# A change to a kernel

A Trainium2 kernel in raw Bass. Each change is traced through the code before it is run; then its result is given, and at the end why.

## The inputs

From the reference program:

~~~python
D_MODEL = 1024
BATCH = 1
SEQ = 1024
DEPTH = 1
DEC_BATCH = 8
DEC_SEQ = 8
PAST_LEN = 8192
PAGE_SIZE = 128
N_META = 16
CHUNK = 64
CONV_W = 4
GDN_HEADS = 4
GDN_DK = 128
GDN_DV = 128
SSD_HEADS = 8
SSD_P = 64
SSD_N = 128
SSD_GROUPS = 2
GDN_QK = GDN_HEADS * GDN_DK
GDN_V = GDN_HEADS * GDN_DV
SSD_INNER = SSD_HEADS * SSD_P
SSD_BC = SSD_GROUPS * SSD_N
MIX_WIDTH = GDN_V + SSD_INNER
GDN_CONV_DIM = 2 * GDN_QK + GDN_V
SSD_CONV_DIM = SSD_INNER + 2 * SSD_BC
IN_DIM = GDN_CONV_DIM + GDN_V + 2 * GDN_HEADS + SSD_INNER + SSD_CONV_DIM + SSD_HEADS
N_EGROUPS = 4
E_PER_GROUP = 8
N_EXPERTS = N_EGROUPS * E_PER_GROUP
TOP_K = 2
D_EXPERT = D_MODEL // 2
MOE_BLOCK = 128
DEEPNORM_ALPHA = (2 * DEPTH) ** 0.25
DEEPNORM_BETA = (8 * DEPTH) ** -0.25
EPS = 1e-6
kernel_name = 'hymba_gdn_ssd_hmoe_step'
~~~

The reference program's inputs, by name, type and shape:

~~~text
x_prompt: float32 [1, 1024, 1024]
x_sample: float32 [8, 8, 1024]
state_gdn: float32 [1, 8, 4, 128, 128]
state_gdn_conv: float32 [1, 8, 3, 1536]
state_ssd: float32 [1, 8, 8, 64, 128]
state_ssd_conv: float32 [1, 8, 3, 1024]
meta_tokens: float32 [16, 1024]
w_in: float32 [1, 1024, 3600]
gdn_conv_w: float32 [1, 4, 1536]
gdn_a_log: float32 [1, 4]
gdn_dt_bias: float32 [1, 4]
gdn_norm_w: float32 [1, 128]
ssd_conv_w: float32 [1, 4, 1024]
ssd_conv_b: float32 [1, 1024]
ssd_a_log: float32 [1, 8]
ssd_dt_bias: float32 [1, 8]
ssd_d: float32 [1, 8]
ssd_norm_w: float32 [1, 512]
w_out: float32 [1, 1024, 1024]
ln1_g: float32 [1, 1024]
ln1_b: float32 [1, 1024]
router_g: float32 [1, 1024, 4]
router_e: float32 [1, 1024, 32]
w1: float32 [1, 32, 1024, 512]
w3: float32 [1, 32, 1024, 512]
w2: float32 [1, 32, 512, 1024]
ln2_g: float32 [1, 1024]
ln2_b: float32 [1, 1024]
~~~

## The kernel

This version passes the check below. Parts that the changes do not touch are left out, as marked.

~~~python
from contextlib import ExitStack
import numpy as np
import concourse.bass as bass
from concourse import mybir
F32 = mybir.dt.float32
I32 = mybir.dt.int32
ALU = mybir.AluOpType
ACT = mybir.ActivationFunctionType
AX = mybir.AxisListType.X
P = 128
D = 1024
KT = D // P
META, SEQ = 16, 1024
SB, SL = 8, 8
TP = META + SEQ
TS = SB * SL
T = TP + TS
T0 = TS + META
# ... lines 19 to 21 left out
GH, DK = 4, 128
SH, SP_, SN, SG = 8, 64, 128, 2
NH = GH + SH
CC = 20
CT = CC + KT
CW = 4
E, EG, EPG = 32, 4, 8
DE = 512
# ... lines 30 to 32 left out
EPS = 1e-6
# ... lines 34 to 39 stand in the diff
    "e_eo", "e_h3", "e_hT", "e_hT_ps", "e_hm", "e_out", "e_s", "e_xT", "e_xT_ps"), 1)
START.update({"e_eo": 2})
def n_of(t):
    return P if t else T0
def m_of(t):
    return P if t else TS
def col_of(t):
    return T0 + P * (t - 1) if t else 0
def row_of(t):
# ... lines 49 to 54 stand in the diff
    k, m = np.arange(n)[:, None], np.arange(n)[None, :]
    same = seq[:, None] == seq[None, :]
    out = [same & (k <= m), same & (k > m)]
    for level in range(LEVELS):
# ... lines 59 to 80 left out
def program(nc, a):
    ctx = ExitStack()
    with ctx:
        sem_names = {}
        starts = {}
        def sem(*names):
            for n in names:
                sem_names[n] = nc.alloc_semaphore(name=n)
                starts[n] = START.get(n.rstrip("01"), START.get(n, 0))
# ... lines 90 to 98 left out
        S = sem_names
        def sb(name, shape, dt=F32):
            return ctx.enter_context(nc.sbuf_tensor("sb_" + name, shape, dt))
        mask = sb("mask", [P, 2 + LEVELS, P])
        smask = sb("smask", [T0, 6, T0])
        ident = sb("ident", [P, P])
        ones = sb("ones", [P, P])
# ... lines 106 to 110 left out
        gam = sb("gam", [P, NTT, NH])
        gend = sb("gend", [P, NT, NH])
# ... lines 113 to 118 stand in the diff
        class Arena:
            def __init__(self, start=0):
                self.at = start
            def __call__(self, parts, *shape):
                n = int(np.prod(shape))
                flat = arena[0:parts, self.at:self.at + n]
                self.at += n
                assert self.at <= arena_bytes // 4, (self.at * 4, shape)
                if len(shape) == 1:
                    return flat
                names = "abcd"[:len(shape)]
                return flat.rearrange(f"p ({' '.join(names)}) -> p {' '.join(names)}",
                                      **{n_: s_ for n_, s_ in zip(names, shape)})
        bank = [ctx.enter_context(nc.psum_tensor(f"bank{i}", [P, 512], F32)) for i in range(8)]
        def bc(ap, *shape):
            return ap.unsqueeze(len(shape) - 1).broadcast_to(list(shape))
        def bc1(ap, *shape):
# ... lines 136 to 147 stand in the diff
        PADT = CW - 1 + TP
        SW = CW - 1 + SL
        raw = [A(P, PADT + SB * SW) for _ in range(NW)]
        acc = [A(P, T) for _ in range(NW)]
        sig = [A(P, T) for _ in range(NW)]
        convw = A(P, CC, CW)
# ... lines 154 to 160 stand in the diff
        sp = [A(P, NTT, NH) for _ in range(5)]
# ... lines 162 to 170 stand in the diff
            return t[:, PADT:].rearrange("p (b s) -> p b s", b=SB)[:, :, off:off + n]
        begin()
        with nc.Block() as block:
            @block.sync
            def _(e):
# ... lines 176 to 182 stand in the diff
                        e.wait_ge(S["p_raw"], n + 1)
# ... lines 184 to 192 stand in the diff
                e.dma_start(past, a["conv_past"]).then_inc(S["p_const"], 16)
# ... lines 194 to 200 left out
                e.dma_start(ident[:], a["c_ident"]).then_inc(S["p_const"], 16)
                load(2)
# ... lines 203 to 224 stand in the diff
                for k in range(KT):
                    e.dma_start(xT[:, k, :], a["xT"][:, k, :]).then_inc(S[f"p_x{k}"], 16)
# ... lines 227 to 273 left out
                e.activation(grt0, bank[6][0:NH, P:P + T0], ACT.Copy).then_inc(S["h_rc"], 1)
                sigmoid(2)
# ... lines 276 to 286 stand in the diff
                    r = n % NW
                    e.wait_ge(S[f"p_w{n % NV}"], 16 * (n // NV) + 16)
                    if n >= NW:
                        e.wait_ge(S["p_raw" if n - NW < CC else "p_silu"], n - NW + 1)
# ... lines 291 to 300 left out
                for t in range(NTT):
                    n, c0 = n_of(t), col_of(t)
# ... lines 303 to 316 left out
                e.matmul(bank[7][:, 32:32 + SB * NH], ones[0:TS, :], sgm.rearrange("p b c -> p (b c)"), start=True, stop=True).then_inc(S["h_gam"], 1)
                project(2)
# ... lines 319 to 325 stand in the diff
                e.memset(ones[:], 1.0).then_inc(S["p_ones"], 1)
# ... lines 327 to 339 left out
                    e.tensor_scalar(sample_part(raw[r], 0, CW - 1), past[:, n:n + 1, :, :].rearrange("p c b s -> p (c b) s"), 1.0, None, ALU.mult).then_inc(S["p_past"], 1)
# ... lines 341 to 357 left out
                    e.tensor_tensor(acc[r], acc[r], sig[r], ALU.mult).then_inc(S["p_silu"], 1)
# ... lines 359 to 403 left out
                e.tensor_tensor(coef[:, :, DTE:DTE + SH], coef[:, :, DT:DT + SH], coef[:, :, EREV + GH:EREV + NH], ALU.mult).then_inc(S["h_v"], 1)
                for n in range(2, CC):
                    if n + 1 < CC:
# ... lines 407 to 413 stand in the diff
        cv = [A(P, CT, P) for _ in range(2)]
# ... lines 415 to 418 left out
        x_tok = A(P, SH, SP_)
        b_tok = A(P, SG, SN)
        k_tok = A(P, GH, DK)
        xdt = A(P, SH, SP_)
        xdte = A(P, SH, SP_)
# ... lines 424 to 426 left out
        at = A(P, GH, P)
# ... lines 428 to 431 left out
        qkm = [A(P, GH, P) for _ in range(2)]
        cbd = A(P, SH, P)
        cbm = A(P, SG, P)
        u = A(P, GH, DK)
        on = A(P, GH, DK)
        y = A(P, 512)
# ... lines 438 to 446 stand in the diff
        F, qrc, rq = [[A(P, GH) for _ in range(2)] for _ in range(3)]
        yss, yse, ypw = [A(P, SG) for _ in range(3)]
# ... lines 449 to 451 left out
        ch = [A(P, SB, P) for _ in range(4)]
# ... lines 453 to 459 stand in the diff
            "qse", "cbm", "cbd", "xdt", "xdte", "xd",
            "lv_bt", "lv_ya", "lv_yb", "lv_ysa", "lv_ysb", "lv_za", "lv_zb", "lv_xa", "lv_xb", "lv_ta", "lv_tb", "lv_xta", "lv_xtb",
            "wt_ps", "wt", "u_ps", "u", "o_ps", "s_ps", "st", "oss", "qrc", "rq", "ots1", "ots2", "ote", "opw", "ogr", "og", "on",
# ... lines 463 to 470 stand in the diff
            return upto(t, levels_of) + level
        def lx(t, level):
            return upto(t, lambda s: levels_of(s) + 1) + 1 + level
        def lt(t, level):
            return upto(t, lambda s: levels_of(s) - 1) + level
        def mk(t):
# ... lines 477 to 482 stand in the diff
            @block.sync
            def _(e):
                def load_cv(t):
                    b = t % 2
# ... lines 487 to 495 stand in the diff
                        e.wait_ge(S["relu"], t)
                        e.dma_start(grow, a["d_gam"][NH * (t - 1):NH * t, :].unsqueeze(0).broadcast_to([P, NH, P])).then_inc(S["l_gr"], 16)
                    else:
                        e.dma_start(grow[:, :, 0:T0], a["d_gam0"].unsqueeze(0).broadcast_to([P, NH, T0])).then_inc(S["l_gr"], 16)
# ... lines 500 to 505 left out
                def store_x1(t):
                    b, m = t % 2, m_of(t)
                    e.wait_ge(S["x1"], t + 1)
                    for name in ("d_x1", "d_acc"):
                        e.dma_start(a[name][row_of(t):row_of(t) + m, :], res[b][0:m]).then_inc(S[f"x1_st{b}"], 16)
                load_cv(0)
# ... lines 512 to 531 stand in the diff
                        load_gam(i + 1)
# ... lines 533 to 541 left out
                e.dma_start(a["o_pssd"], Ht.rearrange("p h d -> p (h d)")).then_inc(S["p_out"], 16)
                e.wait_ge(S["p_out"], 32)
                e.wait_ge(S["z_st"], 16)
                for c in range(4):
                    e.wait_ge(S[f"ch_st{c}"], 32)
                e.wait_ge(S["x1_st0"], 32 * 5)
# ... lines 548 to 553 stand in the diff
                    for h in range(GH):
                        last = e.transpose(YA[0:n, h * P:(h + 1) * P], c[:, 4 + h, 0:n], ident[:])
# ... lines 556 to 559 left out
                def prep_b(i):
# ... lines 561 to 564 left out
                    for h in range(GH):
                        last = e.transpose(ZB[0:n, h * P:(h + 1) * P], c[:, 8 + h, 0:n], ident[:])
# ... lines 567 to 577 stand in the diff
                    if i >= 2:
                        e.wait_ge(S["res1"], i - 1)
# ... lines 580 to 589 stand in the diff
                def prep_d(i):
                    n = n_of(i)
# ... lines 592 to 660 left out
                def ssd_inner(i):
# ... lines 662 to 666 left out
                    for h in range(SH):
                        last = e.matmul(G1[0:m, h * SP_:(h + 1) * SP_], cbd[0:n, h, 0:m], xdt[0:n, h, :], start=True, stop=True)
                    last.then_inc(S["yin_ps"], 1)
# ... lines 670 to 675 stand in the diff
                def ssd_update(i):
                    e.wait_ge(S["y2"], i + 1)
                    e.wait_ge(S["xdte"], i + 1)
# ... lines 679 to 709 left out
                def out_project(p, lo, hi):
                    m = m_of(p)
                    for j in range(lo, hi):
                        half, k = j // KT, j % KT
# ... lines 714 to 719 stand in the diff
                                        start=(k == 0), stop=(k == KT - 1))
                        if k == KT - 1:
# ... lines 722 to 751 stand in the diff
                    for c in range(4):
                        e.wait_ge(S[f"ch_in{c}"], 32)
                        for b in range(SB):
# ... lines 755 to 760 stand in the diff
                    for h in range(GH):
# ... lines 762 to 800 stand in the diff
# ... lines 801 to 868 left out
            def _(e):
                def square(i):
                    e.wait_ge(S[f"l_cv{i % 2}"], uses(i))
                    if i:
                        e.wait_ge(S["cb_ps"], i)
                    n = n_of(i)
                    e.activation(q2[:, :, 0:n], cv[i % 2][:, 0:GH, 0:n], ACT.Square).then_inc(S["q2"], 1)
                def gap(i, lo, hi):
                    n = n_of(i)
                    if lo == 0:
                        e.wait_ge(S["l_gr"], 16 * (i + 1))
                        if i:
                            e.wait_ge(S["at"], i)
                            e.wait_ge(S["qkm"], i)
                            e.wait_ge(S["cbd"], i)
                    for h in range(lo, hi):
                        last = e.activation(dm[0:n, h, 0:n], grow[0:n, h, 0:n], ACT.Relu, bias=gam[0:n, i, h:h + 1], scale=-1.0)
                    if hi == NH:
                        last.then_inc(S["relu"], 1)
                def decay(i):
                    n = n_of(i)
                    e.wait_ge(S["relu"], i + 1)
                    e.activation(dm[0:n, :, 0:n], dm[0:n, :, 0:n], ACT.Exp, scale=-1.0).then_inc(S["dm"], 1)
                    if i:
                        e.wait_ge(S["qd"], i)
                    e.activation(eg[:, :, 0:n], grow[:, 0:GH, 0:n], ACT.Exp).then_inc(S["eg"], 1)
                def keys(i):
# ... lines 896 to 905 left out
                    e.activation(k_tok[0:n].rearrange("p h d -> p (h d)"), YA[0:n, :], ACT.Copy).then_inc(S["k_tok"], 1)
                def wt_copy(p):
# ... lines 908 to 919 stand in the diff
                    if i == 1:
                        e.wait_ge(S["ss_ps"], 4)
                    e.activation(b_tok[0:n].rearrange("p g d -> p (g d)"), G0[0:n, 0:256], ACT.Copy).then_inc(S["b_tok"], 1)
                def o_squares(p):
                    m = m_of(p)
                    e.wait_ge(S["o_ps"], p + 1)
# ... lines 926 to 932 stand in the diff
                    e.wait_ge(S["og"], p + 1)
# ... lines 934 to 940 stand in the diff
                    for bY, bZ, h0, s in HALF:
                        e.wait_ge(S[f"lv_y{s}"], cnt)
                        e.activation(ys[0:n, h0:h0 + 2, 0:n], heads(bY)[0:n, 0:2, 0:n], ACT.Copy).then_inc(S[f"lv_ys{s}"], 1)
# ... lines 944 to 964 left out
                def x1_copy(r, half):
# ... lines 966 to 969 left out
                    else:
                        e.wait_ge(S["z_st"], 16)
                    e.activation(x1T[:, 4 * half:4 * half + 4, 0:m], heads(D0)[:, :, 0:m], ACT.Copy).then_inc(S[f"x{s}"], 1)
                def mix_y(p):
                    m = m_of(p)
# ... lines 975 to 1002 stand in the diff
# ... lines 1003 to 1045 left out
            def _(e):
# ... lines 1047 to 1121 left out
                def scores_b(i):
# ... lines 1123 to 1125 left out
                    e.tensor_tensor(q_, q_, dm[0:n, 0:GH, 0:n], ALU.mult).then_inc(S["qkm"], 1)
                def values(i):
                    n = n_of(i)
# ... lines 1129 to 1142 stand in the diff
                    if i:
# ... lines 1144 to 1173 left out
                    e.scalar_tensor_tensor(og[0:m], opw[0:m], DK ** -0.5, rq[p % 2][0:m], ALU.mult, ALU.mult).then_inc(S["og"], 1)
# ... lines 1175 to 1211 left out
                def y_eps(i):
# ... lines 1213 to 1216 left out
                    e.tensor_scalar(yse[0:m], yss[0:m], 1.0 / 256, EPS, ALU.mult, ALU.add).then_inc(S["yse"], 1)
                def mix_o(p):
                    m = m_of(p)
# ... lines 1220 to 1232 stand in the diff
                        d = ch[c][:, 4 * s:4 * s + 4, :].rearrange("p b d -> p (b d)")
                        last = e.tensor_tensor(d, d, bk[s][:, :], ALU.add)
                    last.then_inc(S["ss_new"], 1)
                def sample_spread(c, src, q):
# ... lines 1237 to 1246 stand in the diff
                scores_b(0)
# ... lines 1248 to 1282 stand in the diff
                    first = p == 0
# ... lines 1284 to 1373 left out
                    e.tensor_tensor(xdte[0:n], x_tok[0:n], bc(coef[0:n, i, DTE:DTE + SH], n, SH, SP_), ALU.mult).then_inc(S["xdte"], 1)
# ... lines 1375 to 1457 left out
        A = Arena()
# ... lines 1459 to 1463 left out
        before = A(P, P)
# ... lines 1465 to 1488 left out
        with nc.Block() as block:
# ... lines 1490 to 1512 left out
            def _(e):
# ... lines 1514 to 1553 left out
                src, dst, s_ = 0, 1, 1
                while s_ < NTT:
                    e.tensor_copy(tot[dst][:, 0:s_, :], tot[src][:, 0:s_, :])
                    step(e.tensor_tensor(tot[dst][:, s_:, :], tot[src][:, s_:, :], tot[src][:, 0:NTT - s_, :], ALU.add))
                    src, dst, s_ = dst, src, 2 * s_
                count, nblk, end, first = row[0], row[1], row[2], row[3]
# ... lines 1560 to 1596 left out
        A = Arena()
# ... lines 1598 to 1611 left out
        with nc.Block() as block:
# ... lines 1613 to 1667 left out
            def _(e):
                last = last_block(e)
                def x_transpose(b):
                    e.wait_ge(S["e_x"], 16 * (b + 1))
                    e.wait_ge(S["e_xT"], b + 1)
                    for k in range(KT):
                        mm = e.transpose(bank[2 + k // 4][:, (k % 4) * P:(k % 4 + 1) * P], xg[:, k * P:(k + 1) * P], ident[:])
                    mm.then_inc(S["e_xT_ps"], 1)
                def up(b, w, bk, done, arrived):
                    e.wait_ge(S[arrived], 32 * (b + 1))
                    for k in range(KT):
                        mm = e.matmul(bank[bk][:], xgT[:, k, :], w[:, k, :], start=(k == 0), stop=(k == KT - 1))
                    mm.then_inc(S[done], 1)
                def h_transpose(b):
                    e.wait_ge(S["e_hm"], b + 2)
                    e.wait_ge(S["e_hT"], b + 1)
                    for k in range(DE // P):
                        mm = e.transpose(bank[4][:, k * P:(k + 1) * P], hm[:, k * P:(k + 1) * P], ident[:])
                    mm.then_inc(S["e_hT_ps"], 1)
                def down(b):
# ... lines 1688 to 1690 left out
                    for s in range(2):
                        for k in range(DE // P):
                            mm = e.matmul(bank[5 + s][:], hT[:, k, :], w2[:, k, s * 512:(s + 1) * 512], start=(k == 0), stop=(k == DE // P - 1))
# ... lines 1694 to 1775 left out
        A = Arena()
# ... lines 1777 to 1856 left out
def layouts(i):
# ... lines 1858 to 1867 left out
    cb = np.concatenate([np.zeros(1536, np.float32), f["ssd_conv_b"][0]])
    past = np.concatenate([f["state_gdn_conv"][0], f["state_ssd_conv"][0]], 2)
    out = {
# ... lines 1871 to 1878 left out
        "head_w": np.concatenate([np.tile(f["gdn_norm_w"][0], GH), f["ssd_norm_w"][0]]).reshape(KT, P).T,
# ... lines 1880 to 1908 left out
~~~

## The check

Each version is built for the chip and then run in the instruction-level simulator with its race detector on. The run must end, and the outputs must be finite and agree with the reference within bounds. A version can fail by a data race, a semaphore race, a deadlock, NaN or inf, wrong values, a read of memory that it has not written, or a refusal by the build. The simulator fills memory that was never written with NaN and refuses most reads of bytes that still belong to an earlier tile.

## Change 1, to the kernel above

~~~diff
--- before.py
+++ after.py
@@ -34,6 +34,10 @@
 NS = 3
 TN = T // NS
 LEVELS = 7
+C1 = CC + 2
+NSLOT = 4
+ZS = ((0, T0 + 2 * P), (T0 + 2 * P, T0 + 5 * P), (T0 + 5 * P, T))
+NZ = NS * (CT - C1)
 BETA, EGAM, EREV, NEG, DT, DTE = 0, 4, 16, 28, 32, 40
 NCF = 48
 START = dict.fromkeys((
@@ -49,6 +53,8 @@
     return TS + P * (t - 1) if t else 0
 def levels_of(t):
     return LEVELS - 1 if t else 3
+def channel(n):
+    return n if n < CC else CC + (n - CC + GH) % KT
 def upto(t, each):
     return sum(each(s) for s in range(t))
 def masks(n, seq):
@@ -113,6 +119,7 @@
         sgend = sb("sgend", [P, SB, NH])
         rlog = sb("rlog", [P, NTT, EG + E])
         lnrow = sb("lnrow", [P, 2, D])
+        hw = sb("hw", [P, KT])
         INC, GT, LV = 0, 1, 2
         arena_bytes = 184 * 1024
         arena = sb("arena", [P, arena_bytes // 4])
@@ -136,12 +143,15 @@
             return ap.unsqueeze(1).broadcast_to(list(shape))
         def heads(ap):
             return ap.rearrange("p (h n) -> p h n", n=P)
-        HI = Arena(arena_bytes // 4 - (KT * D + KT * (EG + E) + SH))
-        wo = HI(P, KT, D)
+        HIGH = arena_bytes // 4 - (NSLOT * KT * P + KT * T + KT * (EG + E) + SH)
+        HI = Arena(HIGH)
+        slot_at = HI.at
+        gw = [HI(P, KT, P) for _ in range(NSLOT)]
+        xw_at = HI.at
+        xT = HI(P, KT, T)
         wr = HI(P, KT, EG + E)
         srow = HI(P, SH)
         A = Arena()
-        xT = A(P, KT, T)
         NW = 2
         NV = 4
         wring = [A(P, KT, P) for _ in range(NV)]
@@ -154,7 +164,6 @@
         convb = A(P, CC)
         past = A(P, CC, SB, CW - 1)
         wsm = A(P, KT, 16)
-        hw = A(P, KT)
         hbias = A(P, NH)
         halog = A(P, NH)
         sm = A(P, NTT, 16)
@@ -162,9 +171,9 @@
         sgm = A(TS, SB, NH)
         grt = A(NT * NH, P)
         grt0 = A(NH, T0)
-        assert A.at <= arena_bytes // 4 - (KT * D + KT * (EG + E) + SH)
+        assert A.at <= HIGH
         sem("p_const", "p_tap", "p_ones", "h_mm", "h_cp", "h_v", "h_t", "h_a", "h_gam", "h_rows", "h_rc", "q_rows", "p_later",
-            "p_mm", "p_raw", "p_past", "p_conv", "p_sig", "p_silu", "p_wo")
+            "p_mm", "p_raw", "p_past", "p_conv", "p_sig", "p_silu")
         sem(*[f"p_x{k}" for k in range(KT)], *[f"p_w{v}" for v in range(NV)])
         sem(*[f"{n}{r}" for n in ("q_store", "q_state") for r in range(NW)])
         def sample_part(t, off, n):
@@ -176,7 +185,7 @@
                 def load(n):
                     if n >= NV:
                         e.wait_ge(S["p_mm"], n - NV + 1)
-                    e.dma_start(wring[n % NV], a["w_conv"][n]).then_inc(S[f"p_w{n % NV}"], 16)
+                    e.dma_start(wring[n % NV], a["w_conv"][channel(n)]).then_inc(S[f"p_w{n % NV}"], 16)
                 def store(n):
                     r = n % NW
                     if n < CC:
@@ -184,9 +193,10 @@
                         e.dma_start(a["o_pconv"][:, n:n + 1, :].rearrange("p c s -> p (c s)"), raw[r][:, TP:PADT]).then_inc(S[f"q_state{r}"], 16)
                         e.dma_start(a["o_sconv"][:, n:n + 1, :, :].rearrange("p c b s -> p (c b) s"), sample_part(raw[r], SL, CW - 1)).then_inc(S[f"q_state{r}"], 16)
                     e.wait_ge(S["p_silu"], n + 1)
-                    e.dma_start(a["d_conv"][:, :, n:n + 1, :].rearrange("t p c n -> p (t c) n"),
+                    ch = channel(n)
+                    e.dma_start(a["d_conv"][:, :, ch:ch + 1, :].rearrange("t p c n -> p (t c) n"),
                                 acc[r][:, T0:T].rearrange("p (t n) -> p t n", n=P)).then_inc(S[f"q_store{r}"], 16)
-                    e.dma_start(a["d_conv0"][:, n:n + 1, :].rearrange("p c n -> p (c n)"), acc[r][:, 0:T0]).then_inc(S[f"q_store{r}"], 16)
+                    e.dma_start(a["d_conv0"][:, ch:ch + 1, :].rearrange("p c n -> p (c n)"), acc[r][:, 0:T0]).then_inc(S[f"q_store{r}"], 16)
                 load(0)
                 e.dma_start(convw, a["conv_w"]).then_inc(S["p_const"], 16)
                 e.dma_start(convb, a["conv_b"]).then_inc(S["p_const"], 16)
@@ -203,22 +213,22 @@
                 load(3)
                 e.dma_start(lnrow[:], a["ln_rows"][:, 0:2, :]).then_inc(S["p_later"], 16)
                 e.dma_start(wr, a["w_router"]).then_inc(S["p_later"], 16)
-                e.dma_start(hw, a["head_w"]).then_inc(S["p_later"], 16)
+                e.dma_start(hw[:], a["head_w"]).then_inc(S["p_later"], 16)
                 e.dma_start(srow, a["ssd_d"]).then_inc(S["p_later"], 16)
-                for n in range(CT):
+                for n in range(C1):
                     store(n)
-                    if n + NV < CT:
+                    if n + NV < C1:
                         load(n + NV)
-                    if n < KT:
-                        e.dma_start(wo[:, n, :], a["w_out"][:, n, :]).then_inc(S["p_later"], 16)
+                    if n < NSLOT:
+                        e.dma_start(gw[n], a["w_conv"][channel(C1 + n)]).then_inc(S["p_later"], 16)
                     if n == KT:
                         e.wait_ge(S["h_rc"], 1)
                         e.dma_start(a["d_gam"], grt).then_inc(S["q_rows"], 16)
                         e.dma_start(a["d_gam0"], grt0).then_inc(S["q_rows"], 16)
-                e.wait_ge(S["p_later"], 16 * (4 + KT))
+                e.wait_ge(S["p_later"], 16 * (4 + NSLOT))
                 e.wait_ge(S["q_rows"], 32)
                 for r in range(NW):
-                    e.wait_ge(S[f"q_store{r}"], 32 * (CT // NW))
+                    e.wait_ge(S[f"q_store{r}"], 32 * (C1 // NW))
                     e.wait_ge(S[f"q_state{r}"], 32 * (CC // NW))
             @block.scalar
             def _(e):
@@ -276,11 +286,8 @@
                 for n in range(3, CC):
                     evict(n)
                     sigmoid(n)
-                for n in range(CC, CT):
+                for n in range(CC, C1):
                     gate(n)
-                    if n == CC:
-                        e.wait_ge(S["p_later"], 16 * (4 + KT))
-                    e.activation(wo[:, n - CC, :], wo[:, n - CC, :], ACT.Copy, scale=hw[:, n - CC:n - CC + 1])
             @block.tensor
             def _(e):
                 def project(n):
@@ -319,7 +326,7 @@
                 e.wait_ge(S["h_a"], 6)
                 e.transpose(bank[6][0:NA, 0:P], gam[:, 1:NTT, :].rearrange("p t c -> p (t c)"), ident[:])
                 e.transpose(bank[6][0:NH, P:P + T0], gam[0:T0, 0, :], ident[0:T0, 0:T0]).then_inc(S["h_rows"], 1)
-                for n in range(3, CT):
+                for n in range(3, C1):
                     project(n)
             @block.vector
             def _(e):
@@ -407,7 +414,7 @@
                         history(n + 1)
                     conv(n)
                     silu(n)
-                for n in range(CC, CT):
+                for n in range(CC, C1):
                     gate(n)
         next_stage()
         A = Arena()
@@ -438,9 +445,11 @@
         yn = A(P, 512)
         St = A(P, GH, DK)
         Ht = A(P, SH, SP_)
-        mixT = A(P, KT, P)
-        res = [A(P, D) for _ in range(2)]
-        x1T = A(P, KT, P)
+        B = Arena(slot_at)
+        mixT = B(P, KT, P)
+        res = [B(P, D) for _ in range(2)]
+        x1T = B(P, KT, P)
+        wo = Arena(xw_at)(P, KT, D)
         q2 = A(P, GH, P)
         sq = A(P, 512)
         kss, kse, krc, kno, qse, oss, ots, ote, opw, og = [A(P, GH) for _ in range(10)]
@@ -453,7 +462,8 @@
         spread = [A(TS, SB, P) for _ in range(2)]
         rs = A(P, GH, 2, T0)
         rh = A(P, GH, TS)
-        assert A.at <= arena_bytes // 4 - (KT * D + KT * (EG + E) + SH)
+        assert A.at <= HIGH
+        zb = [cv[1][:, CC:CT, :].rearrange("p c n -> p (c n)")[:, b * 384:(b + 1) * 384] for b in range(2)]
         YA, YB, ZA, ZB, G0, G1, D0, D1 = [bank[i][:, :] for i in range(8)]
         sem("q2", "eg", "relu", "dm", "qd", "kT_ps", "kk_ps", "qk_ps", "vT_ps", "cb_ps", "xT_ps", "bT_ps", "a0_ps",
             "ssk", "k_tok", "x_tok", "b_tok", "kse", "krc", "F", "kno", "kgn", "kd", "at", "a0", "x0", "xt0", "qkr", "qkm", "vt",
@@ -463,8 +473,9 @@
             "yst_ps", "yin_ps", "h_ps", "ht", "sz_ps", "y1", "y2", "y4", "y5", "yss", "yse", "ypw", "yn",
             "mx_ps", "mixo", "mixy", "out0_ps", "out1_ps", "res0", "res1", "bn", "mv", "mve", "lnp", "xg", "x1",
             "xa_ps", "xa", "xb_ps", "xb", "lg_ps", "rlog",
-            "m_zero", "z_st", "p_out", "s_out",
+            "m_zero", "m_rs", "z_st", "p_out", "s_out", "z_mm", "z_sg", "z_ev", "l_zb0", "l_za0", "l_zc1", "l_wo",
             "rs_ps", "rs", "rh_ps", "rh", "ss_m", "ss_ps", "ss_dec", "ss_new", "sm_ps")
+        sem("z_s0", "z_s1", "z_w0", "z_w1")
         sem("l_cv0", "l_cv1", "l_gr", "l_xr0", "l_xr1", "x1_st0", "x1_st1")
         sem(*[f"ch_in{c}" for c in range(4)], *[f"ch_st{c}" for c in range(4)])
         def lv(t, level):
@@ -477,6 +488,15 @@
             return mask[:] if t else smask[:]
         def uses(t):
             return 16 * (t // 2 + 1)
+        def stored(b, j):
+            return 16 * sum(1 + (s % NS == 0) for s in range(b, j, 2))
+        def bank_of(t, name):
+            return {"cb": (G1, D0), "x": (G0, D1), "o": (G0, D1)}[name][1 if t else 0]
+        def gates_in(e, t, name):
+            if t == 0:
+                e.wait_ge(S[name], 16)
+            if t == 1:
+                e.wait_ge(S["l_zc1"], 16)
         HALF = ((YA, ZA, 0, "a"), (YB, ZB, 2, "b"))
         begin()
         with nc.Block() as block:
@@ -487,9 +507,33 @@
                     if t >= 2:
                         e.wait_ge(S["mixo"], t - 1)
                         e.wait_ge(S["sz_ps"], t - 1)
-                    n = n_of(t)
+                    n, c = n_of(t), CC if t < 2 else CT
                     src = a["d_conv0"] if t == 0 else a["d_conv"][t - 1]
-                    e.dma_start(cv[b][:, :, 0:n], src).then_inc(S[f"l_cv{b}"], 16)
+                    e.dma_start(cv[b][:, 0:c, 0:n], src[:, 0:c, :]).then_inc(S[f"l_cv{b}"], 16)
+                def store_gate(j):
+                    n, (c0, c1), b = channel(C1 + j // NS), ZS[j % NS], j % 2
+                    e.wait_ge(S["z_ev"], j + 1)
+                    w = 0
+                    if c0 == 0:
+                        w = T0
+                        e.dma_start(a["d_conv0"][:, n:n + 1, :].rearrange("p c n -> p (c n)"), zb[b][:, 0:T0]).then_inc(S[f"z_s{b}"], 16)
+                    t0, t1 = (c0 + w - T0) // P, (c1 - T0) // P
+                    e.dma_start(a["d_conv"][t0:t1, :, n:n + 1, :].rearrange("t p c n -> p (t c) n"),
+                                zb[b][:, w:c1 - c0].rearrange("p (t n) -> p t n", n=P)).then_inc(S[f"z_s{b}"], 16)
+                def gates_stored(j):
+                    for b in range(2):
+                        e.wait_ge(S[f"z_s{b}"], stored(b, j))
+                def load_slot(m):
+                    e.wait_ge(S["z_mm"], NS * (m + 1))
+                    e.dma_start(gw[m], a["w_conv"][channel(C1 + NSLOT + m)]).then_inc(S[f"z_w{m}"], 16)
+                def swap_state(c):
+                    e.wait_ge(S["ss_new"], c + 1)
+                    e.dma_start(a["o_sssd"][c], ch[c]).then_inc(S[f"ch_st{c}"], 16)
+                    e.wait_ge(S[f"ch_st{c}"], 16)
+                    e.dma_start(ch[c], a["state_gdn"][c]).then_inc(S[f"ch_in{c}"], 16)
+                def store_state(c):
+                    e.wait_ge(S["ss_new"], 4 + c + 1)
+                    e.dma_start(a["o_sgdn"][c], ch[c]).then_inc(S[f"ch_st{c}"], 16)
                 def load_gam(t):
                     if t:
                         e.wait_ge(S["eg"], t)
@@ -512,20 +556,42 @@
                 load_gam(0)
                 for c in range(4):
                     e.dma_start(ch[c], a["state_ssd"][c]).then_inc(S[f"ch_in{c}"], 16)
-                load_gam(1)
                 load_cv(1)
+                for j in range(6):
+                    store_gate(j)
+                    if j == 0:
+                        load_gam(1)
+                    if j % NS == NS - 1:
+                        load_slot(j // NS)
+                gates_stored(6)
+                e.dma_start(cv[0][:, CC + GH:CT, 0:T0], a["d_conv0"][:, CC + GH:CT, :]).then_inc(S["l_zb0"], 16)
+                for j in range(6, 9):
+                    store_gate(j)
+                store_gate(9)
+                swap_state(0)
+                store_gate(10)
+                swap_state(1)
+                swap_state(2)
+                swap_state(3)
+                for j in range(11, 15):
+                    store_gate(j)
+                store_state(0)
+                store_gate(15)
+                store_state(1)
+                store_gate(16)
+                store_state(2)
+                store_gate(17)
+                e.wait_ge(S["z_mm"], NZ)
+                for k in range(KT):
+                    e.dma_start(wo[:, k, :], a["w_out"][:, k, :]).then_inc(S["l_wo"], 16)
+                gates_stored(NZ)
+                e.dma_start(cv[1][:, CC:CT, :], a["d_conv"][0][:, CC:CT, :]).then_inc(S["l_zc1"], 16)
+                e.dma_start(cv[0][:, CC:CC + GH, 0:T0], a["d_conv0"][:, CC:CC + GH, :]).then_inc(S["l_za0"], 16)
+                store_state(3)
                 load_xr(0)
                 e.wait_ge(S["m_zero"], 1)
                 e.dma_start(a["d_x1"][TO:TO + P, :].rearrange("p (s c) -> p s c", c=P),
                             x1T).then_inc(S["z_st"], 16)
-                for c in range(4):
-                    e.wait_ge(S["ss_new"], c + 1)
-                    e.dma_start(a["o_sssd"][c], ch[c]).then_inc(S[f"ch_st{c}"], 16)
-                    e.wait_ge(S[f"ch_st{c}"], 16)
-                    e.dma_start(ch[c], a["state_gdn"][c]).then_inc(S[f"ch_in{c}"], 16)
-                for c in range(4):
-                    e.wait_ge(S["ss_new"], 4 + c + 1)
-                    e.dma_start(a["o_sgdn"][c], ch[c]).then_inc(S[f"ch_st{c}"], 16)
                 load_xr(1)
                 for i in range(1, NTT + 2):
                     if i + 1 < NTT:
@@ -548,6 +614,20 @@
                 e.wait_ge(S["x1_st1"], 32 * 4)
             @block.tensor
             def _(e):
+                at_gate = [0]
+                def gate_part(count):
+                    for _ in range(count):
+                        j, k = divmod(at_gate[0], KT)
+                        m, (c0, c1) = j // NS, ZS[j % NS]
+                        if k == 0:
+                            if m >= NSLOT and j % NS == 0:
+                                e.wait_ge(S[f"z_w{m - NSLOT}"], 16)
+                            if j >= 2:
+                                e.wait_ge(S["z_ev"], j - 1)
+                        mm = e.matmul((D0, D1)[j % 2][:, 0:c1 - c0], gw[m % NSLOT][:, k, :], xT[:, k, c0:c1], start=(k == 0), stop=(k == KT - 1))
+                        if k == KT - 1:
+                            mm.then_inc(S["z_mm"], 1)
+                        at_gate[0] += 1
                 def prep_a(i):
                     n, c = n_of(i), cv[i % 2]
                     e.wait_ge(S[f"l_cv{i % 2}"], uses(i))
@@ -567,11 +647,14 @@
                     last.then_inc(S["vT_ps"], 1)
                     if i >= 2:
                         e.wait_ge(S["res0"], i - 1)
+                    if i == 1:
+                        e.wait_ge(S["z_ev"], NZ)
                     e.wait_ge(S["q2"], i + 1)
+                    bk = bank_of(i, "cb")
                     for g in range(SG):
-                        e.matmul(D0[0:n, g * P:g * P + n], c[:, 16 + g, 0:n], c[:, 18 + g, 0:n], start=True, stop=True)
+                        e.matmul(bk[0:n, g * P:g * P + n], c[:, 16 + g, 0:n], c[:, 18 + g, 0:n], start=True, stop=True)
                     for h in range(GH):
-                        last = e.matmul(D0[0:n, 256 + h:257 + h], q2[:, h, 0:n], ones[:, 0:1], start=True, stop=True)
+                        last = e.matmul(bk[0:n, 256 + h:257 + h], q2[:, h, 0:n], ones[:, 0:1], start=True, stop=True)
                     last.then_inc(S["cb_ps"], 1)
                 def prep_c(i):
                     n, c = n_of(i), cv[i % 2]
@@ -580,10 +663,13 @@
                     if i == 1:
                         e.wait_ge(S["on"], 1)
                     for h in range(GH):
-                        last = e.transpose(D1[0:n, h * P:(h + 1) * P], c[:, 12 + h, 0:n], ident[:])
+                        last = e.transpose(bank_of(i, "x")[0:n, h * P:(h + 1) * P], c[:, 12 + h, 0:n], ident[:])
                     last.then_inc(S["xT_ps"], 1)
                     if i >= 1:
                         e.wait_ge(S["wt"], i)
+                    else:
+                        gate_part(4)
+                        e.wait_ge(S["x_tok"], 1)
                     for g in range(SG):
                         last = e.transpose(G0[0:n, g * P:(g + 1) * P], c[:, 16 + g, 0:n], ident[:])
                     last.then_inc(S["bT_ps"], 1)
@@ -670,6 +756,7 @@
                 def ssd_gate(i):
                     m = m_of(i)
                     e.wait_ge(S["y1"], i + 1)
+                    gates_in(e, i, "l_zb0")
                     for k in range(4):
                         last = e.transpose(G0[0:m, k * P:(k + 1) * P], cv[i % 2][:, 24 + k, 0:m], ident[:])
                     last.then_inc(S["sz_ps"], 1)
@@ -714,6 +801,8 @@
                         if j == 0:
                             e.wait_ge(S["mixo"], p + 1)
                             e.wait_ge(S["mixy"], p + 1)
+                            if p == 0:
+                                e.wait_ge(S["l_wo"], 16 * KT)
                             if p >= 1:
                                 e.wait_ge(S["rlog"], p)
                         last = e.matmul((D0, D1)[half][0:m, :], mixT[:, k, 0:m], wo[:, k, half * 512:(half + 1) * 512],
@@ -722,30 +811,32 @@
                             last.then_inc(S[f"out{half}_ps"], 1)
                 def sample_ssd():
                     e.wait_ge(S["b_tok"], 1)
+                    e.wait_ge(S["cbm"], 1)
+                    e.wait_ge(S["qse"], 1)
                     for c in range(4):
                         e.wait_ge(S[f"ch_in{c}"], 16)
                         for b in range(SB):
                             last = e.matmul(G1[:, c * TS + b * SL:c * TS + b * SL + SL], ch[c][:, b, :], cv[0][:, 18 + c // 2, b * SL:b * SL + SL], start=True, stop=True)
                     last.then_inc(S["rh_ps"], 1)
+                    gate_part(8)
                     e.wait_ge(S["rh"], 1)
                     for c in range(4):
                         last = e.transpose(G0[0:TS, c * P:(c + 1) * P], rh[:, c, :], ident[:])
                     last.then_inc(S["yst_ps"], 1)
                     ssd_inner(0)
+                    gate_part(8)
                     ssd_gate(0)
                     ssd_update(0)
                     for c in range(4):
                         e.wait_ge(S["ss_m"], c + 1)
-                        if c:
-                            e.wait_ge(S["ss_new"], c)
-                        else:
-                            e.wait_ge(S["x_tok"], 1)
-                            e.wait_ge(S["cbm"], 1)
-                            e.wait_ge(S["qse"], 1)
+                        if c >= 2:
+                            e.wait_ge(S["ss_new"], c - 1)
                         for s in range(2):
-                            last = e.matmul((D0, D1)[s][:, :], b_tok[0:TS, c // 2, :],
+                            last = e.matmul(((YA, YB), (ZA, ZB))[c % 2][s][:, :], b_tok[0:TS, c // 2, :],
                                             spread[c % 2][:, 4 * s:4 * s + 4, :].rearrange("p b d -> p (b d)"), start=True, stop=True)
                         last.then_inc(S["ss_ps"], 1)
+                        if c in (0, 2):
+                            gate_part(8)
                 def sample_gdn():
                     e.wait_ge(S["wt"], 1)
                     e.wait_ge(S["qd"], 1)
@@ -755,6 +846,7 @@
                             last = e.matmul(G0.rearrange("p (h t s) -> p h t s", h=GH, t=2)[:, c, :, b * SL:b * SL + SL], ch[c][:, b, :],
                                             qw[:, :, c, b * SL:b * SL + SL], start=True, stop=True)
                     last.then_inc(S["rs_ps"], 1)
+                    gate_part(8)
                     e.wait_ge(S["rs"], 1)
                     e.wait_ge(S["vt"], 1)
                     e.wait_ge(S["ht"], 1)
@@ -762,39 +854,50 @@
                         e.matmul(G1[0:T0, h * P:(h + 1) * P], XT[0:T0, h, 0:T0], vt[0][0:T0, h, :], start=True, stop=False)
                         last = e.matmul(G1[0:T0, h * P:(h + 1) * P], rs[:, h, 1, :], ident[:], start=False, stop=True)
                     last.then_inc(S["u_ps"], 1)
+                    gate_part(8)
                     e.wait_ge(S["u"], 1)
                     e.wait_ge(S["qkm"], 1)
-                    e.wait_ge(S["ss_new"], 4)
                     for h in range(GH):
-                        e.matmul(D1[0:TS, h * P:(h + 1) * P], rs[:, h, 0, 0:TS], ident[:], start=True, stop=False)
-                        last = e.matmul(D1[0:TS, h * P:(h + 1) * P], qkm[0][0:T0, h, 0:TS], u[0:T0, h, :], start=False, stop=True)
+                        e.matmul(G0[0:TS, h * P:(h + 1) * P], rs[:, h, 0, 0:TS], ident[:], start=True, stop=False)
+                        last = e.matmul(G0[0:TS, h * P:(h + 1) * P], qkm[0][0:T0, h, 0:TS], u[0:T0, h, :], start=False, stop=True)
                     last.then_inc(S["o_ps"], 1)
                     e.wait_ge(S["kd"], 1)
                     for h in range(GH):
                         last = e.matmul(G1[:, h * P:(h + 1) * P], kd[0][TS:T0, h, :], u[TS:T0, h, :], start=True, stop=True)
                     last.then_inc(S["s_ps"], 1)
+                    gate_part(8)
                     for c in range(4):
                         e.wait_ge(S["ss_m"], 4 + c + 1)
-                        if c >= 2:
-                            e.wait_ge(S["ss_new"], 4 + c - 1)
+                        e.wait_ge(S["ss_new"], 4 + c - 1)
                         for s in range(2):
                             last = e.matmul(((YA, YB), (ZA, ZB))[c % 2][s][:, :], kd[0][0:TS, c, :],
                                             spread[c % 2][:, 4 * s:4 * s + 4, :].rearrange("p b d -> p (b d)"), start=True, stop=True)
                         last.then_inc(S["ss_ps"], 1)
-                e.wait_ge(S["m_zero"], 1)
+                        if c < 3:
+                            gate_part(8)
+                e.wait_ge(S["m_rs"], 1)
+                gate_part(8)
                 prep_a(0)
+                gate_part(4)
                 prep_b(0)
+                gate_part(4)
                 prep_c(0)
+                gate_part(4)
                 prep_d(0)
+                gate_part(4)
                 for level in range(1, levels_of(0) + 1):
                     if level == 1:
                         e.wait_ge(S["k_tok"], 1)
                     level_y(0, level)
+                    gate_part(4)
                     level_z(0, level)
+                    gate_part(4 if level < levels_of(0) else 8)
                 sample_ssd()
                 e.wait_ge(S["y5"], 1)
                 wt_product(0)
+                gate_part(8)
                 sample_gdn()
+                assert at_gate[0] == NZ * KT
                 e.wait_ge(S["ss_new"], 8)
                 for i in range(1, NTT + 2):
                     p, r = i - 1, i - 2
@@ -908,12 +1011,18 @@
                     n = n_of(p)
                     e.wait_ge(S["wt_ps"], p + 1)
                     e.activation(qw[:, 1, :, 0:n], heads(G0)[:, :, 0:n], ACT.Copy).then_inc(S["wt"], 1)
+                def gate_sigmoid(j):
+                    c0, c1 = ZS[j % NS]
+                    e.wait_ge(S["z_mm"], j + 1)
+                    if j >= 2:
+                        e.wait_ge(S[f"z_s{j % 2}"], stored(j % 2, j))
+                    e.activation(zb[j % 2][:, 0:c1 - c0], (D0, D1)[j % 2][:, 0:c1 - c0], ACT.Sigmoid).then_inc(S["z_sg"], 1)
                 def tokens(i):
                     n = n_of(i)
                     e.wait_ge(S["xT_ps"], i + 1)
                     if i:
                         e.wait_ge(S["y4"], i)
-                    e.activation(x_tok[0:n].rearrange("p h d -> p (h d)"), D1[0:n, :], ACT.Copy).then_inc(S["x_tok"], 1)
+                    e.activation(x_tok[0:n].rearrange("p h d -> p (h d)"), bank_of(i, "x")[0:n, :], ACT.Copy).then_inc(S["x_tok"], 1)
                     e.wait_ge(S["bT_ps"], i + 1)
                     if i:
                         e.wait_ge(S["h_ps"], i)
@@ -926,7 +1035,7 @@
                     if p:
                         e.wait_ge(S["ots1"], p)
                     for h in range(GH):
-                        last = e.activation(sq[0:m, h * P:(h + 1) * P], D1[0:m, h * P:(h + 1) * P], ACT.Square, accum_out=oss[0:m, h:h + 1])
+                        last = e.activation(sq[0:m, h * P:(h + 1) * P], bank_of(p, "o")[0:m, h * P:(h + 1) * P], ACT.Square, accum_out=oss[0:m, h:h + 1])
                     last.then_inc(S["oss"], 1)
                 def o_normal(p):
                     m = m_of(p)
@@ -934,7 +1043,7 @@
                     if p:
                         e.wait_ge(S["mx_ps"], p)
                     for h in range(GH):
-                        last = e.activation(on[0:m, h, :], D1[0:m, h * P:(h + 1) * P], ACT.Copy, scale=og[0:m, h:h + 1])
+                        last = e.activation(on[0:m, h, :], bank_of(p, "o")[0:m, h * P:(h + 1) * P], ACT.Copy, scale=og[0:m, h:h + 1])
                     last.then_inc(S["on"], 1)
                 def level_y(i, level):
                     n, cnt = n_of(i), lv(i, level)
@@ -975,28 +1084,45 @@
                     e.wait_ge(S["mx_ps"], p + 1)
                     if p:
                         e.wait_ge(S["out1_ps"], p)
-                    e.activation(mixT[:, 4:8, 0:m], heads(G1)[:, :, 0:m], ACT.Copy).then_inc(S["mixy"], 1)
+                    for k in range(4):
+                        last = e.activation(mixT[:, 4 + k, 0:m], G1[:, k * P:k * P + m], ACT.Copy, scale=hw[:, 4 + k:5 + k])
+                    last.then_inc(S["mixy"], 1)
                 square(0)
                 gap(0, 0, NH)
                 decay(0)
+                gate_sigmoid(0)
                 keys(0)
+                gate_sigmoid(1)
                 tokens(0)
+                gate_sigmoid(2)
                 for level in range(1, levels_of(0) + 1):
                     level_y(0, level)
                     if level >= 2:
                         level_t(0, level - 1)
+                    gate_sigmoid(2 + level)
+                gate_sigmoid(6)
                 e.wait_ge(S["rh_ps"], 1)
                 e.activation(rh.rearrange("p c s -> p (c s)"), G1[:, 0:GH * TS], ACT.Copy).then_inc(S["rh"], 1)
+                gate_sigmoid(7)
+                gate_sigmoid(8)
                 y_squares(0)
                 y_normal(0)
+                gate_sigmoid(9)
+                gate_sigmoid(10)
                 wt_copy(0)
+                gate_sigmoid(11)
                 e.wait_ge(S["rs_ps"], 1)
                 e.activation(rs.rearrange("p h t s -> p (h t) s")[:, :, 0:TS], G0.rearrange("p (a s) -> p a s", s=TS), ACT.Copy).then_inc(S["rs"], 1)
-                gap(1, 0, NH)
-                decay(1)
+                gate_sigmoid(12)
+                gate_sigmoid(13)
                 o_squares(0)
                 o_normal(0)
+                gate_sigmoid(14)
+                gap(1, 0, NH)
                 square(1)
+                for j in range(15, NZ):
+                    gate_sigmoid(j)
+                decay(1)
                 for i in range(1, NTT + 2):
                     p, r = i - 1, i - 2
                     prep, post, tail = i < NTT, p < NTT, 0 <= r
@@ -1129,14 +1255,23 @@
                     e.wait_ge(S["vT_ps"], i + 1)
                     e.wait_ge(S["kno"], i + 1)
                     e.tensor_tensor(vt[i % 2][0:n], ZB[0:n, :].rearrange("p (h d) -> p h d", h=GH), bc(kno[0:n], n, GH, DK), ALU.mult).then_inc(S["vt"], 1)
+                def gate_mul(j):
+                    c0, c1 = ZS[j % NS]
+                    n, z = channel(C1 + j // NS) - CC, zb[j % 2][:, 0:c1 - c0]
+                    e.wait_ge(S["z_sg"], j + 1)
+                    bk = (D0, D1)[j % 2][:, 0:c1 - c0]
+                    if n < GH:
+                        e.scalar_tensor_tensor(z, bk, hw[:, n:n + 1], z, ALU.mult, ALU.mult).then_inc(S["z_ev"], 1)
+                    else:
+                        e.tensor_tensor(z, bk, z, ALU.mult).then_inc(S["z_ev"], 1)
                 def cb_mask(i):
-                    n = n_of(i)
+                    n, bk = n_of(i), bank_of(i, "cb")
                     e.wait_ge(S["cb_ps"], i + 1)
                     if i:
                         e.wait_ge(S["cbd"], i)
                         e.wait_ge(S["rq"], i)
-                    e.tensor_tensor(cbm[0:n, :, 0:n], heads(D0[:, 0:256])[0:n, :, 0:n], bc1(mk(i)[0:n, INC, 0:n], n, SG, n), ALU.mult).then_inc(S["cbm"], 1)
-                    e.tensor_scalar(qse[0:n], D0[0:n, 256:260], EPS, None, ALU.add).then_inc(S["qse"], 1)
+                    e.tensor_tensor(cbm[0:n, :, 0:n], heads(bk[:, 0:256])[0:n, :, 0:n], bc1(mk(i)[0:n, INC, 0:n], n, SG, n), ALU.mult).then_inc(S["cbm"], 1)
+                    e.tensor_scalar(qse[0:n], bk[0:n, 256:260], EPS, None, ALU.add).then_inc(S["qse"], 1)
                 def cb_decay(i):
                     n = n_of(i)
                     e.wait_ge(S["cbm"], i + 1)
@@ -1220,13 +1355,14 @@
                     e.wait_ge(S["mx_ps"], p + 1)
                     if p:
                         e.wait_ge(S["out1_ps"], p)
+                    gates_in(e, p, "l_za0")
                     e.tensor_tensor(mixT[:, 0:4, 0:m], heads(G0)[:, :, 0:m], cv[p % 2][:, CC:CC + 4, 0:m], ALU.mult).then_inc(S["mixo"], 1)
                 def logits(r):
                     m = m_of(r)
                     e.wait_ge(S["lg_ps"], r + 1)
                     e.tensor_copy(rlog[0:m, r, :], D0[0:m, 0:EG + E]).then_inc(S["rlog"], 1)
-                def sample_state(c, hs, both):
-                    bk = (D0, D1) if both else ((YA, YB), (ZA, ZB))[c % 2]
+                def sample_state(c, hs):
+                    bk = ((YA, YB), (ZA, ZB))[c % 2]
                     e.wait_ge(S["ss_ps"], hs + c + 1)
                     e.wait_ge(S["ss_dec"], hs + c + 1)
                     for s in range(2):
@@ -1237,10 +1373,11 @@
                     if q >= 2:
                         e.wait_ge(S["ss_ps"], q - 1)
                     e.tensor_tensor(spread[c % 2], bc1(src, TS, SB, P), bc(seqcol[:], TS, SB, P), ALU.mult).then_inc(S["ss_m"], 1)
-                e.memset(rs, 0.0)
-                e.memset(x1T, 0.0).then_inc(S["m_zero"], 1)
+                e.memset(rs, 0.0).then_inc(S["m_rs"], 1)
+                gate_mul(0)
                 scales(0)
                 lower(0)
+                gate_mul(1)
                 begin_x(0)
                 begin_xt(0)
                 scores_a(0)
@@ -1248,35 +1385,53 @@
                 values(0)
                 cb_mask(0)
                 q_recip(0)
+                gate_mul(2)
                 cb_decay(0)
                 for level in range(1, levels_of(0) + 1):
+                    gate_mul(2 + level)
                     level_x(0, level)
+                gate_mul(6)
+                e.wait_ge(S["xdte"], 1)
+                sample_spread(0, xdte[0:TS, 0:2, :].rearrange("p h d -> p (h d)"), 0)
+                sample_spread(1, xdte[0:TS, 2:4, :].rearrange("p h d -> p (h d)"), 1)
+                gate_mul(7)
                 y_sum(0)
                 y_direct(0)
+                gate_mul(8)
                 y_gate(0)
                 e.wait_ge(S["h_ps"], 1)
                 e.tensor_copy(Ht.rearrange("p h d -> p (h d)"), G1[:, :]).then_inc(S["ht"], 1)
                 y_eps(0)
-                e.wait_ge(S["xdte"], 1)
-                for c in range(4):
-                    sample_spread(c, xdte[0:TS, 2 * c:2 * c + 2, :].rearrange("p h d -> p (h d)"), c)
-                    if c:
-                        sample_state(c - 1, 0, True)
-                sample_state(3, 0, True)
+                sample_state(0, 0)
+                gate_mul(9)
+                sample_spread(2, xdte[0:TS, 4:6, :].rearrange("p h d -> p (h d)"), 2)
+                sample_state(1, 0)
+                sample_spread(3, xdte[0:TS, 6:8, :].rearrange("p h d -> p (h d)"), 3)
+                gate_mul(10)
+                sample_state(2, 0)
+                sample_state(3, 0)
+                gate_mul(11)
+                gate_mul(12)
                 u_scale(0)
+                gate_mul(13)
                 e.wait_ge(S["u"], 1)
                 sample_spread(0, u[0:TS, 0, :], 4)
                 sample_spread(1, u[0:TS, 1, :], 5)
                 e.wait_ge(S["s_ps"], 1)
                 e.tensor_copy(St.rearrange("p h d -> p (h d)"), G1[:, :]).then_inc(S["st"], 1)
                 o_scale_a(0)
-                sample_state(0, 4, False)
+                gate_mul(14)
+                sample_state(0, 4)
                 sample_spread(2, u[0:TS, 2, :], 6)
                 o_scale_b(0)
-                sample_state(1, 4, False)
+                gate_mul(15)
+                sample_state(1, 4)
                 sample_spread(3, u[0:TS, 3, :], 7)
-                sample_state(2, 4, False)
-                sample_state(3, 4, False)
+                gate_mul(16)
+                sample_state(2, 4)
+                gate_mul(17)
+                e.memset(x1T, 0.0).then_inc(S["m_zero"], 1)
+                sample_state(3, 4)
                 for i in range(1, NTT + 2):
                     p, r = i - 1, i - 2
                     prep, post, tail = i < NTT, p < NTT, 0 <= r
~~~

### Trace

1. Hunks in order.
- Constants: C1=22, NSLOT=4, ZS, NZ=3*(28-22)=18. `channel` permutes the gate channels.
- `hw` leaves the arena. HI now holds gw, xT, wr and srow.
- Stage 1 projects only 22 columns. It preloads gw and no longer loads or scales wo.
- Stage 2: mixT, res and x1T overlay gw, wo overlays xT, and zb lies in cv[1]. Semaphores z_mm, z_sg, z_ev, z_s0, z_s1, z_w0, z_w1, l_z*, l_wo and m_rs are new.
- Sync stores the gates, reloads the slots, and interleaves the state swaps.
- TensorE: `gate_part` uses D0/D1. The t=0 products move to G1/G0, and the sample updates move to YA..ZB.
- ScalarE: `gate_sigmoid`, with hw applied in `mix_y`. VectorE: `gate_mul`, `gates_in`, and a new order.

2. Space. T=1104, so HIGH = 47104-(4096+8832+288+8) = 33880 words. B takes 1024+2048+1024 = 4096, exactly the four slots. wo takes 8192 of xT's 8832. The old limit was 38616; it drops by 4736 while A loses 4096, so 640 words of slack are needed. Stage 2 arrays are partly left out, so that total cannot be formed. Stage 1 loses 8840 and fits.

3. Channels. n=20..27 maps to 24,25,26,27,20,21,22,23. Stage 1 makes 24 and 25; stage 2 makes 26,27,20..23. The old code scaled rows of wo by hw. Now `if n < GH` multiplies gates 20..23 by hw 0..3, and `mix_y` scales rows 4..7. The product is the same.
The ZS widths are 336, 384, 384. Part 0 stores T0=80 columns and then blocks 0..2; the others store blocks 2..5 and 5..8. Two zb of 384 fit the 1024 columns of cv[1][20:28], and `load_cv(1)` fills only channels 0:20.

4. Stage 1 counts. p_later gets lnrow, wr, hw, srow and 4 slots = 16*8, as waited. q_store gets 32*11 per ring entry. The gw preloads are therefore complete before stage 2.

5. Gate store counters. `stored(b, j)` counts two DMAs for each part 0. For j=2 it gives 32, from two DMAs of j=0. For j=6 each parity gives 64. The next DMA on that semaphore needs z_ev of the next same-parity gate, so each wait needs the full sum. The Trainium skill page "DMA: Bandwidth & Descriptors" warns about two in-flight DMAs filling an intermediate count; these waits ask for all issued increments. Closed.

6. Overlays. x1T is memset after `gate_mul(17)`, behind z_mm 18. wo loads follow `e.wait_ge(S["z_mm"], NZ)`, and the first out_project waits l_wo 128. gw[0] is reloaded after z_mm 3, and m=4 waits z_w0. gw[1] is reloaded after z_mm 6, with z_w1 at m=5. cv[0] gates wait l_zb0 and l_za0; cv[1] gates wait l_zc1, which is issued after all zb stores. Closed.

7. PSUM moves. x in G0 is read under x_tok before the b transposes. cb in G1 is read under cbm/qse before `sample_ssd` writes G1. For o in G0, rs was already waited. SSD updates c=2 and 3 wait ss_new 1 and 2. GDN c=0 reuses YA, last read by SSD state 2, and waits ss_new 3. D0 at i=1 waits z_ev 18. For the first YA write, ss_m comes from VectorE after level_x. No conflict in the printed lines.

8. TensorE gate progress:
- j0 is complete before prep_a, j1 after prep_b, j2 after prep_c.
- j3, j4, j5 complete inside levels 1, 2, 3; j6 after level_z(3).
- j7 follows rh_ps, j8 ssd_inner, j9 SSD c=0, j10 SSD c=2, j11 wt_product.
- j12 follows rs_ps, j13 u_ps, j14 s_ps; j15, j16, j17 follow GDN c=0,1,2.
The total is 18*8 = 144, as asserted.

9. Does a cycle appear early? j2 waits z_ev 1; `gate_mul(0)` needs only sigmoid 0, after decay(0). Level 2's y needs level_x(0,1), behind gate_mul(3); sigmoid 3 follows level_y(0,1) on ScalarE. These run. In the middle, j8 needs z_ev 7, from gate_mul(6) after level_x 3. Sigmoid 9 follows y_normal(0), whose inputs precede gate_mul(9). Running too.
Sync: store_gate(10) precedes swap_state(1..3), and all four SSD updates come before gate_mul(11). j12's sigmoid needs store 10. Closed.

10. Late part, around j=14. ScalarE order is `gate_sigmoid(13)`, `o_squares(0)`, `o_normal(0)`, `gate_sigmoid(14)`. `o_normal` begins with `e.wait_ge(S["og"], p + 1)`, so sigmoid 14 cannot issue before og reaches 1.
VectorE order is `o_scale_a(0)`, `gate_mul(14)`, `sample_state(0, 4)`, `sample_spread(2, ...)`, `o_scale_b(0)`. `gate_mul(14)` waits `e.wait_ge(S["z_sg"], j + 1)` = 15, which only sigmoid 14 supplies.
Which half posts og? The line is `e.scalar_tensor_tensor(og..., opw..., DK ** -0.5, rq...).then_inc(S["og"], 1)`; its def line is left out. It consumes opw, the last of the chain oss, ots, ote, opw, so it belongs at the end of the two-part scale, which is `o_scale_b`. Then ScalarE waits for og, behind VectorE's gate_mul(14), while VectorE waits for sigmoid 14, behind `o_normal(0)`. Each queue is in order, per the Trainium skill's PSUM page ("strict FIFO"), so neither moves. Before the change nothing between the two halves waited on ScalarE past o_normal.

11. Could anything free it? z_sg is posted only by `gate_sigmoid`, and values 1..14 come from j=0..13. TensorE has z_mm 15 already. Only og inside `o_scale_a` would avoid the cycle, and that split would leave the second half nothing that `o_normal` needs.

12. Remainder: gates 15..17 have sigmoid and mul after both halves, and the sync stores follow the same order. `gap(1)` needs at, qkm and cbd, posted earlier. No further fault.

13. Weighing. Spaces, counters and overlays close as far as printed. The one fault is the ScalarE/VectorE cycle at j=14. It holds on every schedule if og is posted by `o_scale_b`, as the dataflow indicates; the def line is unseen, so some doubt stays. The forecast is a deadlock.

Verdict before the run: it deadlocks (chance of passing: 30 in 100).

### Result

The version deadlocked.

~~~text
DeadlockException: Deadlock detected!
simulate(): machine quiescent with 42 timeline(s) still parked — deadlock:
  core 0 I-1657: parked on SemWait { wait: SyncWait { sync_type: semaphore, id: 205, ant_name: Some("z_ev"), wait_mode: sem_ge_imm, wait_value: Some(15), wait_reg: None }, receive_overhead_ns: 0 }
  core 0 I-2189: parked on SemWait { wait: SyncWait { sync_type: semaphore, id: 205, ant_name: Some("z_ev"), wait_mode: sem_ge_imm, wait_value: Some(15), wait_reg: None }, receive_overhead_ns: 29 }
  core 0 I-4461: parked on SemWait { wait: SyncWait { sync_type: semaphore, id: 164, ant_name: Some("og"), wait_mode: sem_ge_imm, wait_value: Some(1), wait_reg: None }, receive_overhead_ns: 8 }
[cut]
~~~

## Trying a fix

Step 10 found this cycle: `og` is parked at 1 in `o_normal(0)`, and `z_ev` at 15 fits `store_gate(14)` and TensorE's j=16. The message is cut before any `z_sg` line. Sigmoid 14 must issue before `o_normal(0)`; moving it keeps VectorE's order.

~~~diff
--- before.py
+++ after.py
@@ -1117,6 +1117,6 @@
                 gate_sigmoid(13)
                 o_squares(0)
+                gate_sigmoid(14)
                 o_normal(0)
-                gate_sigmoid(14)
                 gap(1, 0, NH)
                 square(1)
~~~

Sigmoid 14 needs z_mm 15, posted after s_ps, and the store of gate 12; neither needs og. gate_mul(14) then runs, the GDN c=0 update follows, and o_scale_b(0) likely posts og. Gates 15 to 17 find their matmuls, stores and states in order. No count or space changes. The risk is a race or wrong value in the later tiles, or a left-out wait, that the deadlock hid. Chance of passing: 77 in 100.

The patched version passed the check.

The run confirms that the one reordering ends the cycle; the patched version was not run on a chip. It cures the fault: every wait and the whole change stay, and `o_normal(0)` only gives up its place ahead of gate 14. "Sigmoid 14 must issue before `o_normal(0)`" is too strong: `gate_mul(14)` could likely go after `o_scale_b(0)` instead. That `o_scale_b` posts `og` was inferred from the dataflow of the printed `og` line, because its def line is left out.

## Why change 1 failed

The deciding rule is in the code, each engine's program order against its semaphore waits, with the Trainium skill's "PSUM — Partial Sum Buffer" page stating strict FIFO for ScalarE and VectorE. Before the change VectorE had no gate product between the two scale halves, so no wait there depended on work behind `o_normal(0)`. A chip would hang too by that rule (not run).

The trace in hindsight. The forecast was right. Step 10 decided it, by comparing the two engines' orders. Steps 10 and 11 both placed the `og` increment by dataflow, from a def line that is left out; the deadlock and the pass of the patched version, which makes a single move, bear that reading out. Step 2 left the stage 2 space total open; the program was built and simulated, so the space sufficed. The trace named no second fault, and the run showed none.

To carry over. When work is interleaved on two in-order engines that feed each other, compare both orders pair by pair: an item that one engine waits for must not stand in the other's queue behind a wait that only later work of the first engine can satisfy.
